# A change to a kernel

A Trainium2 kernel in Tile. Each change is traced through the code before it is run; then its result is given, and at the end why.

## The reference

~~~python
import math
import jax, jax.numpy as jnp
from jax import lax
import numpy as np
D_MODEL = 1024
BATCH = 1
SEQ = 512
DEPTH = 1
MEM_LEN = 256
EPS = 1e-6
S5_WIDTH = 512
S5_GROUP = 16
S5_GROUPS = S5_WIDTH // S5_GROUP
S5_STATE = 64
SGU_WIDTH = 1024
SGU_HEADS = 8
SGU_HEAD_DIM = SGU_WIDTH // SGU_HEADS
CHUNK = 128
XATTN_HEADS = 4
XATTN_HEAD_DIM = D_MODEL // XATTN_HEADS
D_FF = ((8 * D_MODEL // 3 + 255) // 256) * 256
OFF_U = S5_WIDTH
OFF_V = OFF_U + SGU_WIDTH
OFF_GA = OFF_V + SGU_WIDTH
OFF_GB = OFF_GA + D_MODEL
IN_COLS = OFF_GB + D_MODEL
kernel_name = "hybrid_s5_gmlp_gated_encoder"
def rms_norm(x, g):
    xf = x.astype(jnp.float32)
    y = xf * lax.rsqrt(jnp.mean(xf * xf, axis=-1, keepdims=True) + EPS)
    return (y * g.astype(jnp.float32)).astype(x.dtype)
def layer_norm(x, g, b):
    xf = x.astype(jnp.float32)
    mu = jnp.mean(xf, axis=-1, keepdims=True)
    xc = xf - mu
    y = xc * lax.rsqrt(jnp.mean(xc * xc, axis=-1, keepdims=True) + EPS)
    return (y * g.astype(jnp.float32) + b.astype(jnp.float32)).astype(x.dtype)
def _linear_recurrence(e1, e2):
    a1, b1 = e1
    a2, b2 = e2
    return a1 * a2, a2 * b1 + b2
def s5_scan(u, lam_re, lam_im, log_step, b_re, b_im, c_re, c_im, reverse):
    f32 = jnp.float32
    seq = u.shape[0]
    lam = lax.complex(lam_re.astype(f32), lam_im.astype(f32))
    step = jnp.exp(log_step.astype(f32))[:, None]
    lam_bar = jnp.exp(lam * step)
    b = lax.complex(b_re.astype(f32), b_im.astype(f32))
    b_bar = ((lam_bar - 1.0) / lam)[..., None] * b
    bu = jnp.einsum('gpc,lbgc->lbgp', b_bar, u.astype(jnp.complex64))
    a = jnp.broadcast_to(lam_bar[None, None], (seq, 1) + lam_bar.shape)
    _, states = lax.associative_scan(_linear_recurrence, (a, bu), axis=0, reverse=reverse)
    c = lax.complex(c_re.astype(f32), c_im.astype(f32))
    return jnp.einsum('gcp,lbgp->lbgc', c, states).real
def s5_branch(xa, lam_re, lam_im, log_step, b_re, b_im, c_re, c_im, d, w_glu):
    f32 = jnp.float32
    bsz, seq, _ = xa.shape
    u = xa.astype(f32).reshape(bsz, seq, S5_GROUPS, S5_GROUP).transpose(1, 0, 2, 3)
    y = d.astype(f32).reshape(S5_GROUPS, S5_GROUP) * u
    for direction, reverse in ((0, False), (1, True)):
        y = y + s5_scan(u, lam_re[direction], lam_im[direction], log_step[direction],
                        b_re[direction], b_im[direction], c_re[direction], c_im[direction],
                        reverse)
    y = jax.nn.gelu(y.transpose(1, 0, 2, 3).reshape(bsz, seq, S5_WIDTH))
    y = y * jax.nn.sigmoid(y @ w_glu.astype(f32))
    return y.astype(xa.dtype)
def sgu_branch(zu, zv, ln_g, ln_b, w_s, bias):
    bsz, seq, _ = zu.shape
    zu = jax.nn.gelu(zu)
    zv = layer_norm(jax.nn.gelu(zv), ln_g, ln_b)
    zv = zv.reshape(bsz, seq // CHUNK, CHUNK, SGU_HEADS, SGU_HEAD_DIM)
    sv = jnp.einsum('hts,bnshd->bnthd', w_s, zv) + bias.T[None, None, :, :, None]
    return zu * sv.reshape(bsz, seq, SGU_WIDTH)
def memory_cross_attention(hn, memn, w_q, w_k, w_v, w_o):
    bsz, seq, _ = hn.shape
    q = (hn @ w_q).reshape(bsz, seq, XATTN_HEADS, XATTN_HEAD_DIM)
    k = (memn @ w_k).reshape(bsz, MEM_LEN, XATTN_HEADS, XATTN_HEAD_DIM)
    v = (memn @ w_v).reshape(bsz, MEM_LEN, XATTN_HEADS, XATTN_HEAD_DIM)
    s = jnp.einsum('blhd,bmhd->bhlm', q, k).astype(jnp.float32) * (XATTN_HEAD_DIM ** -0.5)
    p = jax.nn.softmax(s, axis=-1).astype(v.dtype)
    o = jnp.einsum('bhlm,bmhd->blhd', p, v).reshape(bsz, seq, D_MODEL)
    return o @ w_o
def swiglu(hn, w_gate, w_up, w_down):
    return (jax.nn.silu(hn @ w_gate) * (hn @ w_up)) @ w_down
def setup_inputs(seed: int = 0) -> dict:
    key = jax.random.key(seed)
    ks = iter(jax.random.split(key, 40))
    f32 = jnp.float32
    def nrm(shape, scale):
        return jax.random.normal(next(ks), shape, f32) * scale
    def gain(shape):
        return 1.0 + nrm(shape, 0.02)
    L, G, P, C, H = DEPTH, S5_GROUPS, S5_STATE, S5_GROUP, SGU_HEADS
    n_idx = jnp.arange(P, dtype=f32)
    lam_re = -0.5 + nrm((L, 2, G, P), 0.01)
    lam_im = math.pi * n_idx + nrm((L, 2, G, P), 0.01)
    log_step = jax.random.uniform(next(ks), (L, 2, G), f32, math.log(1e-3), math.log(1e-1))
    return {
        "x": nrm((BATCH, SEQ, D_MODEL), 1.0),
        "mem": nrm((BATCH, MEM_LEN, D_MODEL), 1.0),
        "mix_norm_g": gain((L, D_MODEL)),
        "w_in": nrm((L, D_MODEL, IN_COLS), D_MODEL ** -0.5),
        "s5_lam_re": lam_re,
        "s5_lam_im": lam_im,
        "s5_log_step": log_step,
        "s5_b_re": nrm((L, 2, G, P, C), (2 * C) ** -0.5),
        "s5_b_im": nrm((L, 2, G, P, C), (2 * C) ** -0.5),
        "s5_c_re": nrm((L, 2, G, C, P), (2 * P) ** -0.5),
        "s5_c_im": nrm((L, 2, G, C, P), (2 * P) ** -0.5),
        "s5_d": nrm((L, S5_WIDTH), 1.0),
        "s5_w_glu": nrm((L, S5_WIDTH, S5_WIDTH), S5_WIDTH ** -0.5),
        "sgu_ln_g": gain((L, SGU_WIDTH)),
        "sgu_ln_b": nrm((L, SGU_WIDTH), 0.02),
        "sgu_w": nrm((L, H, CHUNK, CHUNK), 0.5 * CHUNK ** -0.5),
        "sgu_bias": 1.0 + nrm((L, H, CHUNK), 0.02),
        "w_proj_a": nrm((L, S5_WIDTH, D_MODEL), S5_WIDTH ** -0.5),
        "w_proj_b": nrm((L, SGU_WIDTH, D_MODEL), SGU_WIDTH ** -0.5),
        "w_out": nrm((L, D_MODEL, D_MODEL), D_MODEL ** -0.5),
        "xattn_norm_g": gain((L, D_MODEL)),
        "mem_norm_g": gain((D_MODEL,)),
        "w_q": nrm((L, D_MODEL, D_MODEL), D_MODEL ** -0.5),
        "w_k": nrm((L, D_MODEL, D_MODEL), D_MODEL ** -0.5),
        "w_v": nrm((L, D_MODEL, D_MODEL), D_MODEL ** -0.5),
        "w_xo": nrm((L, D_MODEL, D_MODEL), D_MODEL ** -0.5),
        "ffn_norm_g": gain((L, D_MODEL)),
        "w_gate": nrm((L, D_MODEL, D_FF), D_MODEL ** -0.5),
        "w_up": nrm((L, D_MODEL, D_FF), D_MODEL ** -0.5),
        "w_down": nrm((L, D_FF, D_MODEL), D_FF ** -0.5),
        "final_norm_g": gain((D_MODEL,)),
    }
def reference(x, mem, mix_norm_g, w_in, s5_lam_re, s5_lam_im, s5_log_step, s5_b_re, s5_b_im,
              s5_c_re, s5_c_im, s5_d, s5_w_glu, sgu_ln_g, sgu_ln_b, sgu_w, sgu_bias,
              w_proj_a, w_proj_b, w_out, xattn_norm_g, mem_norm_g, w_q, w_k, w_v, w_xo,
              ffn_norm_g, w_gate, w_up, w_down, final_norm_g):
    memn = rms_norm(mem, mem_norm_g)
    h = x
    for i in range(DEPTH):
        n = rms_norm(h, mix_norm_g[i])
        proj = n @ w_in[i]
        xa = proj[..., :OFF_U]
        zu = proj[..., OFF_U:OFF_V]
        zv = proj[..., OFF_V:OFF_GA]
        gate_a = jax.nn.sigmoid(proj[..., OFF_GA:OFF_GB])
        gate_b = jax.nn.sigmoid(proj[..., OFF_GB:])
        ya = s5_branch(xa, s5_lam_re[i], s5_lam_im[i], s5_log_step[i], s5_b_re[i], s5_b_im[i],
                       s5_c_re[i], s5_c_im[i], s5_d[i], s5_w_glu[i])
        yb = sgu_branch(zu, zv, sgu_ln_g[i], sgu_ln_b[i], sgu_w[i], sgu_bias[i])
        merged = gate_a * (ya @ w_proj_a[i]) + gate_b * (yb @ w_proj_b[i])
        h = h + merged @ w_out[i]
        h = h + memory_cross_attention(rms_norm(h, xattn_norm_g[i]), memn,
                                       w_q[i], w_k[i], w_v[i], w_xo[i])
        h = h + swiglu(rms_norm(h, ffn_norm_g[i]), w_gate[i], w_up[i], w_down[i])
    return rms_norm(h, final_norm_g)
_drawn_inputs = setup_inputs
def setup_inputs(seed=0):
    import zlib
    import numpy as np
    out = dict(_drawn_inputs(seed))
    spreads = {}
    factors = {'mix_norm_g': 4.973,
     's5_lam_re': 64.0,
     's5_lam_im': 27.456,
     's5_log_step': 27.8,
     's5_b_re': 38.816,
     's5_b_im': 38.68,
     's5_c_re': 38.816,
     's5_c_im': 38.144,
     'sgu_ln_g': 8.0,
     'sgu_ln_b': 8.0,
     'sgu_bias': 7.868,
     'xattn_norm_g': 8.0,
     'mem_norm_g': 8.0,
     'ffn_norm_g': 16.855,
     'final_norm_g': 7.673}
    for name, (base, spread) in spreads.items():
        noise = np.random.default_rng([zlib.crc32(name.encode()), seed]).standard_normal(out[name].shape)
        drawn = base * np.exp(spread * noise) if base else spread * noise
        out[name] = __import__('jax').numpy.asarray(drawn.astype(out[name].dtype))
    for name, factor in factors.items():
        out[name] = (out[name] * factor).astype(out[name].dtype)
    return out
~~~

## The kernel

This version passes the check below. Parts that the changes do not touch are left out, as marked.

~~~python
import math
from contextlib import ExitStack
import concourse.bass as bass
import concourse.tile as tile
from concourse import mybir
from concourse._compat import with_exitstack
from concourse.masks import make_identity
F32 = mybir.dt.float32
F32R = mybir.dt.float32r
AF = mybir.ActivationFunctionType
ALU = mybir.AluOpType
AX = mybir.AxisListType
PSUM = bass.MemoryType.PSUM
DRAM = bass.MemoryType.DRAM
P = 128
D = 1024
T = 512
NT = T // P
KD = D // P
M = 256
NM = M // P
# ... lines 22 to 24 left out
C = 16
# ... lines 26 to 36 left out
NCH = T // Q
# ... lines 38 to 45 left out
def hybrid_layer_kernel(
    ctx: ExitStack,
# ... lines 48 to 50 left out
    w_proj_a, w_proj_b, w_out, xattn_norm_g, mem_norm_g, w_q, w_k, w_v, w_xo,
    ffn_norm_g, w_gate, w_up, w_down, final_norm_g,
    out,
):
    nc = tc.nc
    x, mem, out = x[0], mem[0], out[0]
    w_in, w_glu, w_proj_a, w_proj_b, w_out = w_in[0], s5_w_glu[0], w_proj_a[0], w_proj_b[0], w_out[0]
    w_q, w_k, w_v, w_xo = w_q[0], w_k[0], w_v[0], w_xo[0]
    w_gate, w_up, w_down = w_gate[0], w_up[0], w_down[0]
    cp = ctx.enter_context(tc.tile_pool(name="const", bufs=1))
    wp = ctx.enter_context(tc.tile_pool(name="weights", bufs=3))
    sp = ctx.enter_context(tc.tile_pool(name="slots", bufs=1))
    np_ = ctx.enter_context(tc.tile_pool(name="norm", bufs=2))
    dp = ctx.enter_context(tc.tile_pool(name="scratch", bufs=1, space=DRAM))
    pm = ctx.enter_context(tc.tile_pool(name="pmain", bufs=5, space=PSUM))
    pa = ctx.enter_context(tc.tile_pool(name="paux", bufs=3, space=PSUM))
    def bank(name):
# ... lines 68 to 76 stand in the diff
        halved[0] = hi, lo
        return hi
    pinned, halved = [False], [None]
    in_order = tc.keep_in_program_order
    LOADS, SPLITS, FAR = 3, 2, 7
# ... lines 82 to 95 stand in the diff
        tc.add_manual_dep(ins.ins, first.ins.name, mybir.DependencyInfo(
            mybir.DependencyClass.NoSync, mybir.DependencyReason.DATA), reason="order of the casts")
    APART = (48, 112)
    def halves_at(t, k, n, off):
        return tuple(t[:, i * k * n + o:(i + 1) * k * n + o].rearrange("p (k n) -> p k n", k=k)
                     for i, o in enumerate(off))
    sums_pool = [None]
    def sums_place(i, k, n, off=(0, 0)):
        return halves_at(sums_pool[0].tile([P, 2 * k * n + 128], F32R, tag=f"s{i}", name=f"s{i}", bufs=1), k, n, off)
# ... lines 105 to 111 stand in the diff
            for i in range(0, k, k // parts):
                ins = nc.sync.dma_start(got["raw"][:, i:i + k // parts], block(w, kb + i, k // parts, c0, n))
# ... lines 114 to 127 stand in the diff
    stp, powers = [None], []
    scratch, begun_sums = [None], {}
    def plan_unit(w, c0, ordered=False, lazy=False, borrow=False):
        kh = KD // 2
        b = lambda i, j: block(w, i * kh, kh, c0 + 256 * j, 256)
        r = {}
        def fresh(nm):
            if borrow and nm == "b21":
                r[nm] = scratch[0].rearrange("p a (b c) -> p (a b) c", c=256)
                return r[nm]
            r[nm] = (wp if nm == "b11" else stp[0]).tile([P, kh, 256], F32, tag="raw" if nm == "b11" else nm,
                                                         name=nm, bufs=3 if nm == "b11" else 2)
            return r[nm]
        def plain(nm, src):
            def f():
                ins = nc.sync.dma_start(fresh(nm), src)
                if ordered:
                    in_order(ins)
            return f
        def onto(nm, src):
            def f():
                add = nc.gpsimd.dma_start(r[nm], src, accum_op=ALU.add)
                if ordered and len(powers) >= NT:
# ... lines 151 to 155 left out
        def make(nm, *then):
            def f():
                ops = halves(r[nm])
                if then and not lazy:
                    tt(*then)
                return ops
            return f
        def sixth():
            ops = make("t", "b11", "t", "b11", ALU.subtract)()
# ... lines 165 to 167 left out
        if lazy:
            for q, then in ((6, ("t", "t", "b22", ALU.add)), (7, ("b11", "t", "b11", ALU.subtract)),
                            (4, ("t", "t", "b21", ALU.add))):
                begun_sums[q] = lambda x=then: in_order(nc.vector.tensor_tensor(r[x[0]], r[x[1]], r[x[2]], x[3]))
        return {q: ((w, c0, q), loads, made) for q, loads, made in (
            (1, [(4, plain("b11", b(0, 0)))], make("b11")),
            (2, [(4, plain("b21", b(1, 0)))], make("b21")),
            (5, [(7, plain("t", b(0, 0))), (5, onto("t", b(0, 1))), (5, plain("b22", b(1, 1)))],
             make("t", "t", "t", "b22", ALU.add)),
            (6, [], sixth),
            (7, [], make("b11")),
            (4, [], make("t")),
            (3, [], make("b22")))}
    PSRC = {1: (0, 0), 2: (1, 0), 3: (1, 1)}
    def pair_block(w, i, j, n):
        return block(w, i * KD // 2, KD // 2, 512 * n + 256 * j, 256)
# ... lines 184 to 186 left out
    def plan_pair(w, sums, early):
        ahead, spare = (LOADS, 0) if early else (LOADS + 1, 2)
        for b, (q, n) in enumerate( ((1, 0), (5, 0), (2, 0), (6, 0), (1, 1), (7, 0), (2, 1), (4, 0)) + (
                ((6, 1), (3, 0)) if early else ((3, 0), (6, 1))) + ((7, 1), (5, 1), (4, 1), (3, 1))):
            got = {}
            def load(q=q, n=n, got=got, other=b % (3 + spare) > 2):
                got["raw"] = (xsp[0] if other else wp).tile([P, KD // 2, 256], F32, tag="xs" if other else "raw",
                                                           name="wraw", bufs=2 if other else 3)
                nc.sync.dma_start(got["raw"], pair_block(w, *PSRC[q], n) if q in PSRC else sums[q, n])
            plan.append(((w, 512 * n, q), [(ahead, load)], lambda got=got: halves(got.pop("raw"))))
    msum = {q: dp.tile([P, KD // 2, 256], F32, name=f"msum{q}") for q in (4, 5, 6, 7)}
    def mixed_block(i, j):
        return block((w_gate, w_up)[j], i * KD // 2, KD // 2, FS, 256)
    def plan_mixed():
        def entry(q, tag, ahead):
            got = {}
            def load():
                got["raw"] = (wp if tag == "raw" else stp[0]).tile([P, KD // 2, 256], F32, tag=tag, name="wraw",
                                                                   bufs=3 if tag == "raw" else 2)
                in_order(nc.sync.dma_start(got["raw"], mixed_block(*PSRC[q]) if q in PSRC else msum[q]))
            def make():
                ops = halves(got.pop("raw"), 1 if q == 1 else None)
                if q == 1:
                    behind(cast[0], xo_cast[0])
                return ops
            return (w_gate, FS, q), [(ahead, load)], make
        return {q: entry(q, tag, ahead) for q, tag, ahead in (
            (1, "raw", 4), (2, "b21", 4), (5, "t", 7), (6, "b22", 5), (7, "raw", 5), (4, "b21", 5), (3, "b22", 4))}
    def plan_units(units, down):
        made = [plan_mixed()] + [plan_unit(*u, ordered=i < 2, lazy=i == 0, borrow=i == 1) for i, u in enumerate(units[1:])]
        plan.extend(made[n][q] for n, q in LEAD)
        for i, m in list(enumerate(made))[2:]:
            nx = made[i + 1] if i + 1 < len(made) else {}
            between = [nx[1]] if nx else down[:1]
            plan.extend([m[5], m[6]] + between + [m[7], nx[2] if nx else down[1], m[4], m[3]])
        plan.extend(down[2:])
# ... lines 223 to 225 left out
    def down_block(i, jc, c):
        row, k = (4 * c + 2 * i, 2) if c < CHUNKS - 1 else (NF - 2 + i, 1)
        return block(w_down, row, k, 512 * (1 - jc), 512)
    def down_sum(q, c):
        return dsum[q][:, 2 * c:min(2 * c + 2, NF // 2), :]
    def plan_sums(places):
        jobs = []
        pairs = {5: ((0, 0), (0, 1)), 7: ((0, 1), (1, 1)), 6: (None, (1, 1)), 4: (None, (1, 0))}
        for w, sums, qs in ((w_proj_b, bsum, (5, 7, 6)), (w_q, qsum, (5,)), (w_proj_b, bsum, (4,)), (w_q, qsum, (7, 6, 4))):
            for q in qs:
                first, more = pairs[q]
                for n in range(2):
                    jobs.append((sums[q, n], sums[q + (-1 if q == 6 else 2), n] if first is None else
                                 pair_block(w, *first, n), pair_block(w, *more, n)))
        for q, i, jc, more in ((5, 0, 0, lambda c: down_block(0, 1, c)), (7, 0, 1, lambda c: down_block(1, 1, c)),
                               (6, 1, 1, lambda c: down_sum(5, c)), (4, 1, 0, lambda c: down_sum(6, c))):
            for c in range(CHUNKS):
                jobs.append((down_sum(q, c), down_block(i, jc, c), more(c)))
        for q in (5, 7, 6, 4):
            first, more = pairs[q]
            jobs.append((msum[q], msum[q + (-1 if q == 6 else 2)] if first is None else mixed_block(*first), mixed_block(*more)))
        assert len(jobs) == len(places)
# ... lines 248 to 253 stand in the diff
                got = {}
                def load(q=q, c=c, got=got):
                    src = down_block(*DSRC[q], c) if q in DSRC else down_sum(q, c)
                    got["raw"] = wp.tile([P, 2, 512], F32, tag="raw", name="wraw", bufs=3)[:, :src.shape[1]]
                    nc.sync.dma_start(got["raw"], src)
                def make(q=q, c=c, got=got):
                    make_tokens(q, c)
                    return halves(got.pop("raw"))
                entries.append(((w, q, c), [(LOADS, load)], make))
    plan_tok(w_in, OFF_V, KD, parts=2)
    for c0 in range(0, SW, 256):
        plan_feat(w_in, c0, KD)
    plan_tok(w_in, OFF_V + 512, KD)
    first_copy = len(plan)
    for c0 in range(0, D, 256):
        plan_feat(w_in, OFF_GA + c0, KD)
    for c0 in range(0, GW, 256):
        plan_feat(w_in, OFF_U + c0, KD)
    for c0 in range(0, D, 256):
        plan_feat(w_in, OFF_GB + c0, KD)
    plan_pair(w_proj_b, bsum, True)
    for c0 in range(0, SW, 256):
# ... lines 276 to 285 stand in the diff
    plan_tok(w_xo, 0, KD)
    xo_cast = []
    for i in range(4):
        plan_block(w_xo, 2 * i, 2, 512, 512, place=(None, None, 2, 4)[i], ordered=True,
                   then=xo_cast.append if i == 1 else None)
    FS = 2560
    UNITS = [(w_gate, FS)] + [(w, c0) for c0 in range(0, FS, 512) for w in (w_gate, w_up)]
    LEAD = ((0, 1), (1, 1), (0, 2), (2, 1), (1, 2), (2, 2), (0, 5), (1, 5), (0, 6), (1, 6), (0, 7), (1, 7), (0, 4), (0, 3),
            (1, 4), (1, 3))
    down_tokens, down_plan = [], []
# ... lines 296 to 304 stand in the diff
        used_w[0] += 1
        assert len(plan[i][0]) == len(key) and plan[i][0][1:] == key[1:] and plan[i][0][0] is key[0]
        for j in range(i, min(i + FAR + 1, len(plan))):
            begin(j, i)
            if j - 1 >= len(tiles) and j - 1 <= i + SPLITS:
                split_w(j - 1)
        for j in range(len(tiles), min(i + SPLITS + 1, len(plan))):
            split_w(j)
        tile_, tiles[i] = tiles[i], None
        return tile_
    def begin(j, i):
        loads = plan[j][1]
        while loads and j - loads[0][0] <= i:
            loads.pop(0)[1]()
    def load_raw(j):
        begin(j, j)
    def split_w(j):
        tiles.append(plan[j][2]())
    def little(a, b):
        return nc.tensor.matmul(aux("idle")[0:16, 0:16], a[:, 0:16], b[:, 0:16], start=True, stop=True)
    def mm3(ps, a, b, start, stop, free=False, turn=False, parted=False):
        for i, (x, y) in enumerate(((0, 0), (0, 1), (1, 0))):
            m = nc.tensor.matmul(ps, a[x], b[y], start=start and i == 0, stop=stop and i == 2, skip_group_check=free)
            if turn:
                in_order(m)
            if parted and i < 2:
                if i:
                    behind(m, idle)
                else:
                    idle = little(a[0], b[0])
                    behind(idle, m)
    def feat(w, c0, act, nk, evac, n=T, kpt=4, parts=1, ps=None, part=None):
        if part is not None:
            for kb in range(0, nk, kpt):
                feat_block(ps, (kb,) + next_w(w, kb, kpt, c0, 256), act, nk, kpt, part[0], not part[1])
                tick(2.6)
# ... lines 341 to 344 left out
        ps = ps or [bank("pf0"), bank("pf1")]
        ws = []
        for kb in range(0, nk, kpt):
            ws.append((kb,) + next_w(w, kb, kpt, c0, 256))
            if parts == 1:
                feat_block(ps, ws.pop(), act, nk, kpt, slice(0, n))
                tick(5.2 * n / T)
        for i in range(parts if parts > 1 else 0):
            for x in ws:
                feat_block(ps, x, act, nk, kpt, slice(i * n // parts, (i + 1) * n // parts))
            tick(5.2 * len(ws) / parts)
        for j in range(2):
            evac(c0 // P + j, j, ps[j][:, :n])
    def feat_block(ps, x, act, nk, kpt, tsl, fresh=True):
        kb, hi, lo = x
        for j in range(2):
            cs = slice(j * P, (j + 1) * P)
            for k in range(kpt):
                kk = kb + k
                mm3(ps[j][:, tsl], (hi[:, k, cs], lo[:, k, cs]), (act[0][:, kk, tsl], act[1][:, kk, tsl]),
                    kk == 0 and fresh, kk == nk - 1, not fresh)
    RATE = 0.8
    def tokm(w, c0, act, nk, evac, ntok=NT, last=2, kpt=2, cut=None, t0=0, parted=False):
        toks = range(t0, t0 + ntok)
        ps = {t: bank(f"pt{t - t0}") for t in toks}
        nw = nk // kpt
        held = []
        full = slice(0, 512)
        for wi in range(nw):
            hi, lo = next_w(w, wi * kpt, kpt, c0, 512)
            held.append((wi, hi, lo))
            if wi < nw - last:
                todo, held = held, []
                for t in toks:
                    end = cut is not None and t == ntok - 1 and wi == nw - last - 1
                    tok_block(ps[t], t, todo, act, kpt, full, wi == 0, end)
                    if end:
                        cut(None, ps[t])
                tick(1.3 * ntok)
        for t in toks:
            if cut is not None and t == ntok - 1:
                for i in range(2):
                    p = aux("pcut", (P, 256))
                    tok_block(p, t, held, act, kpt, slice(256 * i, 256 * i + 256), True, True)
                    cut(i, p)
            else:
                tok_block(ps[t], t, held, act, kpt, full, nw == last, True, parted=parted and t == toks[-1])
                evac(t, ps[t])
            tick(1.3 * len(held))
    def tok_block(ps, t, ws, act, kpt, cs, first, final, turn=False, parted=False):
        tsl = slice(t * P, (t + 1) * P)
        for i, (wi, hi, lo) in enumerate(ws):
            for k in range(kpt):
                kk = wi * kpt + k
# ... lines 399 to 411 left out
    def tick(us=5.2):
        side["now"] += us / 5.2
        run_due()
        side["credit"] = min(side["credit"] + us * side["rate"], us)
        while side["credit"] > 0.0 and side["gen"] is not None:
            try:
                used = next(side["gen"])
            except StopIteration:
                side["gen"] = None
                return
            if used is None:
                side["credit"] = 0.0
                return
            side["credit"] -= used
    def gain(src, name, late=False):
# ... lines 427 to 437 left out
    def sum_sq(dst, src, sq=None, bias=0.0):
        if sq is None:
            sq = np_.tile([P, 512], F32, tag="ev", name="sq", bufs=2)
        act = nc.scalar.activation(sq[:, :src.shape[-1]], src, AF.Square, bias=bias, accum_out=dst)
        if pinned[0]:
            in_order(act)
# ... lines 444 to 451 left out
    HALF = (slice(0, 512), slice(512, 1024))
# ... lines 453 to 457 left out
    def rms_scale(src, g, dst, ss=None):
# ... lines 459 to 461 left out
    def turn_halves(src, part=(0, 1)):
# ... lines 463 to 469 left out
    def to_feat(src, hi, lo, tsl, full=None, skip=None, part=(0, 1), copied=False):
# ... lines 471 to 480 left out
    xsp = [None]
    def norm_feat(src, g, hi, lo, tsl, ss=None, full=None, skip=None):
        xs = xsp[0].tile([P, D], F32, tag="xs", name="xs", bufs=2)
# ... lines 484 to 486 left out
    NEAR, AWAY = {"A": 0, "B": 0, "C": 16, "D": 0, "E": 16}, {"A": 48, "B": 48, "C": 0, "D": 48, "E": 0}
    def slot(tag, shape, dt, name, place=NEAR):
        n = math.prod(shape[1:])
        t = sp.tile([P, KD * T + ROOM[tag]], dt, tag=tag, name=name)[:, place[tag]:place[tag] + n]
        return t.rearrange("p (a b c) -> p a b c", a=shape[1], b=shape[2]) if len(shape) == 4 else (
            t.rearrange("p (a b) -> p a b", a=shape[1]))
    def token_slot(name, place=NEAR):
        return tuple(slot(tag, (P, KD, T), F32R, name, place) for tag in "BC")
# ... lines 495 to 518 left out
    first_w = {i: [wp.tile([P, 2, 512], F32R, tag=n, name=f"w{n}", bufs=3) for n in ("hi", "lo")] for i in range(3)}
    def first_products(t, w, k):
        ts = slice(t * P, (t + 1) * P)
        kk = 2 * w + k
        hi, lo = first_w[w]
        mm3(pt[t], (xn_hi[:, kk, ts], xn_lo[:, kk, ts]), (hi[:, k], lo[:, k]), kk == 0, False, turn=pinned[0])
    def first_rows():
        sums, roots, facs, turned = {}, {}, {}, {}
        raw = [plan[i][3].pop("raw") for i in range(3)]
# ... lines 528 to 542 left out
        def sc(t, q):
            xs = xt[:, t, HALF[q]]
# ... lines 545 to 552 left out
        def hi(t, q):
            in_order(nc.scalar.copy(feat_part(xn_hi, t, q), turned[t, q]))
        def lo(t, q):
# ... lines 556 to 571 left out
        for step in ORDER.split():
# ... lines 573 to 588 left out
    def s5_setup():
# ... lines 590 to 600 left out
        for i, src in enumerate((s5_lam_re, s5_lam_im)):
            nc.sync.dma_start(lrows[G * i:G * i + G], src[0].rearrange("d g p -> g d p"))
        ps = aux("plam", (P, 2, G))
# ... lines 604 to 608 left out
        for c0 in range(0, C, C // 2):
# ... lines 610 to 614 left out
        for i, src in enumerate((s5_c_re, s5_c_im)):
# ... lines 616 to 635 left out
        a, rho, th, n, sn, hs, cs = (small() for _ in range(7))
# ... lines 637 to 645 left out
        A_.activation(hs, th, AF.Sin, scale=0.5)
# ... lines 647 to 649 left out
        t0, t1 = small(), small()
# ... lines 651 to 670 left out
        for src in (pr, pi):
# ... lines 672 to 981 left out
        xa = np_.tile([P, Q, NCH], F32, tag="ev", name="xa", bufs=2)
        nc.scalar.copy(xa, ps.rearrange("p (n l) -> p l n", l=Q)[:, ::-1, :])
        nc.sync.dma_start(ud[m * P:(m + 1) * P], xa)
    for c0 in range(0, SW, 256):
# ... lines 986 to 991 left out
    def layer_norm(t):
        nm, ss, ms, r = (np_.tile([P, 1 + (k == "ss")], F32, tag=k, name=k, bufs=2) for k in ("nm", "ss", "ms", "r"))
# ... lines 994 to 1031 left out
    gad = dp.tile([KD, P, T], F32, name="gad")
    def ga_evac(m, j, ps):
        z = np_.tile([P, T], F32, tag="ev", name="gas", bufs=2)
# ... lines 1035 to 1042 left out
    for c0 in range(OFF_GA, OFF_GB, 256):
# ... lines 1044 to 1047 left out
        ps = bank("psv")
# ... lines 1049 to 1057 left out
    K0, K1, T0, T1 = slice(0, 4), slice(4, 8), slice(0, 256), slice(256, 512)
    zf = []
    def zu_evac(m, j, ps):
        h = m - OFF_U // P
        if h < 4:
            if j == 0:
                zf.append(np_.tile([P, 2, T], F32, tag="gain", name="zf", bufs=2))
            z, ts = zf[-1][:, j, :], T0
        else:
            z, ts = np_.tile([P, T], F32, tag="ev", name="zu", bufs=2), slice(0, T)
# ... lines 1068 to 1074 left out
        t = np_.tile([P, 2, 256], F32, tag="ev", name="s3", bufs=2)
        nc.vector.tensor_tensor(t, zf[i][:, :, T0], zf[i][:, :, T1], ALU.subtract)
        split(yb_hi[:, k, T1], yb_lo[:, k, T1], t)
    for c0 in range(OFF_U, OFF_V, 256):
        feat(w_in, c0, xn, KD, zu_evac)
    def product(ps, u, q, start, ops):
        hi, lo = next_w(u[0], u[1], q)
# ... lines 1082 to 1099 left out
        t = np_.tile([P, 2, 256], F32, tag="ev", name=name, bufs=2)
        nc.scalar.copy(t, x)
        return t
    def minus(x, t):
        nc.vector.tensor_tensor(t, x, t, ALU.subtract)
        return t
    part = slot("A", (P, KD, T), F32, "part")
    def gb_evac(m, j, ps):
        in_order(nc.scalar.activation(part[:, m - OFF_GB // P, :], ps, AF.Sigmoid))
    bops = {q: (yb_hi[:, ks, ts], yb_lo[:, ks, ts])
            for q, ks, ts in ((1, K0, T0), (2, K1, T0), (7, K0, T1), (4, K1, T1))}
    def pair_sum(i):
        lw = slice(2 * i + 4, 2 * i + 6)
        z0, z1 = zf[i][:, :, T0], zf[i][:, :, T1]
        for yb_ in yb:
            nc.vector.tensor_tensor(z1, z1, yb_[:, lw, T1].bitcast(F32), ALU.subtract)
        nc.vector.tensor_tensor(z0, z1, z0, ALU.subtract)
    def last_sum(i):
        k, lw, z0 = slice(2 * i, 2 * i + 2), slice(2 * i + 4, 2 * i + 6), zf[i][:, :, T0]
        for yb_ in yb:
            nc.vector.tensor_tensor(z0, z0, yb_[:, lw, T0].bitcast(F32), ALU.add)
        split(bops[3][0][:, k], bops[3][1][:, k], z0)
    for i in range(2):
        later(1 + 1.5 * i, lambda i=i: pair_sum(i))
    for c0 in range(0, D, 256):
        feat(w_in, OFF_GB + c0, xn, KD, gb_evac)
    s12 = slot("C", (P, 4, 4, 256), F32R, "s12", AWAY)
    s4 = slot("B", (P, 2, 4, 256), F32R, "s4", AWAY)
    bops[5], bops[6], bops[3] = (s12[:, 0], s12[:, 1]), (s12[:, 2], s12[:, 3]), (s4[:, 0], s4[:, 1])
    for q, ts in ((5, T1), (6, T0)):
        for i in range(2):
            k = slice(2 * i, 2 * i + 2)
            split(bops[q][0][:, k], bops[q][1][:, k], zf[i][:, :, ts])
    def gated(n, f, ts, src):
        dst = part[:, 4 * n + 2 * f:4 * n + 2 * f + 2, ts]
# ... lines 1135 to 1142 left out
    gated(0, 0, T0, bv)
# ... lines 1144 to 1147 left out
    b_product(x1, 1, 1, True)
    v1 = seed(x1)
    store_outputs(1)
    for i in range(2):
        last_sum(i)
    b_product(bx, 0, 7)
    u3 = kept(bx, "u3")
    b_product(v1, 1, 2)
    store_outputs(1)
    gated(1, 0, T0, v1)
    gated(0, 1, T1, minus(bq, u3))
    b_product(bx, 0, 4)
    gated(0, 0, T1, bx)
    b_product(x1, 1, 6)
    u1 = zf[0][:, :, T0]
    nc.scalar.copy(u1, x1)
# ... lines 1164 to 1175 stand in the diff
    gated(0, 1, T0, minus(bq, u2))
    b_product(x1, 1, 7)
    u3 = kept(x1, "u3")
    for m in range(4):
        in_order(nc.scalar.copy(yg_hi[:, m, :], ygt[:, m, :]))
        nc.vector.tensor_tensor(yg_lo[:, m, :], ygt[:, m, :], yg_hi[:, m, :].bitcast(F32), ALU.subtract)
    bq = unit_bank("bq")
    b_product(bq, 1, 5, True)
    gated(1, 1, T1, minus(bq, u3))
    b_product(x1, 1, 4)
# ... lines 1186 to 1193 stand in the diff
        nc.vector.tensor_tensor(z2.rearrange("p n l -> p l n"), ps.rearrange("p (l n) -> p l n", l=Q),
                                ygt[:, m, :].rearrange("p (l n) -> p l n", l=Q), ALU.mult)
        split(ya_hi[:, m, :], ya_lo[:, m, :], z2.rearrange("p n l -> p (n l)"))
# ... lines 1197 to 1226 stand in the diff
        nc.sync.dma_start(mt, mem[t * P:(t + 1) * P, :])
        later(0.5, lambda: mem_scale(t, mt))
    def mem_scale(t, mt):
        rms_scale(mt, g_mem, mt)
# ... lines 1231 to 1239 stand in the diff
            nc.vector.tensor_tensor(h[:, t, HALF[half]], h[:, t, HALF[half]], ps, ALU.add)
            sum_sq(hss[:, layer, t, half:half + 1], h[:, t, HALF[half]])
            if half == 1:
                fin(t, hss[:, layer, t, :])
            elif fin0 is not None:
                fin0(t)
        return f
# ... lines 1247 to 1255 stand in the diff
    vts = []
    def k_evac(m, j, ps):
        split(kt_hi[:, m, :], kt_lo[:, m, :], ps)
    def v_evac(half):
        def f(t, ps):
            if not vts:
                vt = ap_.tile([P, 2, NM, D], F32R, tag="vt", name="vt", bufs=1)
                vts.extend((vt[:, 0], vt[:, 1]))
            vt_hi, vt_lo = vts
            cs = slice(half * 512, half * 512 + 512)
            split(vt_hi[:, t, cs], vt_lo[:, t, cs], ps)
        return f
    hops = {q: (hn_hi[:, ks, ts], hn_lo[:, ks, ts])
            for q, ks, ts in ((1, K0, T0), (2, K1, T0), (7, K0, T1), (4, K1, T1))}
    sd, se = (sp.tile([P, KD * T + ROOM[tag]], F32R, tag=tag, name="hs" + tag.lower()) for tag in "DE")
    part_at = lambda t, i: t[:, i:i + 1024].rearrange("p (k n) -> p k n", k=4)
    hops[6], hops[5] = halves_at(sd, 4, 256, APART), halves_at(se, 4, 256, (0, 64))
    hops[3] = (part_at(sd, 2176 + APART[0]), part_at(se, 2048 + 64))
    def token_sums():
        h11, h12, h21, h22 = (hfull[:, k, t] for t in (T0, T1) for k in (K0, K1))
        for q, dst, x, y, op in ((5, h22, h21, h22, ALU.subtract), (7, h21, h11, h21, ALU.subtract),
                                 (6, h11, h22, h11, ALU.subtract), (3, h12, h12, h11, ALU.add)):
            nc.vector.tensor_tensor(dst, x, y, op)
            later(0.5 * len(sums), lambda q=q, dst=dst: split(*hops[q], dst))
            sums.append(q)
    sums = []
    later(2, token_sums)
    for c0 in range(0, D, 256):
        feat(w_k, c0, mn, KD, k_evac, n=M)
    for half in range(2):
        tokm(w_v, half * 512, mn, KD, v_evac(half), ntok=NM, parted=half == 1)
    qs = {}
    def query_part(hd, ts, src):
        if hd not in qs:
            qq = mq_tile("qq", 0).rearrange("p (h k t) -> p h k t", h=2, k=2)
            qs[hd] = (qq[:, 0], qq[:, 1])
        split(qs[hd][0][:, :, ts], qs[hd][1][:, :, ts], src)
    def scores(hd):
        q_hi, q_lo = qs.pop(hd)
        scale = XD ** -0.5
        prob = ap_.tile([P, NT, M], F32, tag="prob", name="prob", bufs=1) if hd % 2 == 0 else \
            np_.tile([P, NT, M], F32, tag="gain", name="prob", bufs=2)
        for i in range(2):
            ps = bank("psc").rearrange("p (t m) -> p t m", t=2)
            for tt in range(2):
                t = 2 * i + tt
                tsl = slice(t * P, (t + 1) * P)
                for k in range(2):
                    mm3(ps[:, tt, :], (q_hi[:, k, tsl], q_lo[:, k, tsl]),
                        (kt_hi[:, 2 * hd + k, :], kt_lo[:, 2 * hd + k, :]), k == 0, k == 1)
            mx, nm, sm, rs = (ap_.tile([P, 2], F32, tag=k, name=k, bufs=4) for k in ("mx", "nm", "sm", "rs"))
            nc.vector.tensor_reduce(mx, ps, AX.X, ALU.max)
            nc.vector.tensor_scalar(nm, mx, -scale, None, ALU.mult)
            for tt in range(2):
                nc.scalar.activation(prob[:, 2 * i + tt, :], ps[:, tt, :], AF.Exp, bias=nm[:, tt:tt + 1],
                                     scale=scale, accum_out=sm[:, tt:tt + 1])
            nc.vector.reciprocal(rs, sm)
            for tt in range(2):
                nc.vector.tensor_scalar(prob[:, 2 * i + tt, :], prob[:, 2 * i + tt, :], rs[:, tt:tt + 1], None, ALU.mult)
        return prob
    def turn(hd, prob):
        p_hi, p_lo = pts[hd] = tuple(ap_.tile([P, NM, T], F32R, tag=n, name=n, bufs=2) for n in ("p_hi", "p_lo"))
# ... lines 1318 to 1323 left out
        for mt, ps in enumerate(banks):
            split(p_hi[:, mt, :], p_lo[:, mt, :], ps.rearrange("p t m -> p (t m)"))
    def values(hd, p_hi, p_lo, parts=(0, 1), turn=False):
# ... lines 1327 to 1333 left out
    def query_product(ps, n, q, start=False):
# ... lines 1335 to 1384 left out
    ps = {t: bank(f"pt{t}") for t in range(NT)}
# ... lines 1386 to 1412 left out
    fp = ff.enter_context(tc.tile_pool(name="ffn", bufs=1))
    sums_pool[0] = fp
    sx = ExitStack()
    stp[0] = sx.enter_context(tc.tile_pool(name="units", bufs=2))
    full = fp.tile([P, KD, T], F32, tag="full", name="full", bufs=1)
    scaled = {}
    def scale_row(t, ss):
        xs = scaled[t] = xsp[0].tile([P, D], F32, tag="xs", name="xs", bufs=2)
        rms_scale(h[:, t, :], g_f, xs, ss)
    def turn_row(t):
# ... lines 1423 to 1425 left out
        xs = scaled.pop(t)
        for q, ps in turn_halves(xs).items():
            nc.scalar.copy(full[:, 4 * q:4 * q + 4, t * P:(t + 1) * P], ps)
    fin = add_evac(1, 1, scale_row)
    held, ps = [], {}
    def first_blocks(t):
        ps[t] = bank(f"pt{t}")
# ... lines 1433 to 1457 left out
    def acts(unit, f):
        if unit < 4:
            return (a_up, a_lo_)[f][:, 2 * unit:2 * unit + 2, :]
        if not rest:
            rest.append(fp.tile([P, KD, T], F32, tag="full", name="rest", bufs=1))
# ... lines 1463 to 1469 left out
    def fifth_part(t, between=None):
# ... lines 1471 to 1473 left out
        hi, lo = (x[:, :, r] for x in ops[5])
# ... lines 1475 to 1497 left out
    def copied(x, name):
        t = stp[0].tile([P, 2, 256], F32, tag="u2", name="u2", bufs=2) if name == "u2" else \
            np_.tile([P, 2, 256], F32, tag="ev", name="u3", bufs=2)
# ... lines 1501 to 1549 left out
    made, last_job = {}, []
# ... lines 1551 to 1554 left out
    def make_tokens(q, c):
# ... lines 1556 to 1558 left out
        hi, lo = made[q, c] = sums_place((1, 2, 4)[len(made) % 3], 4, 256)
        f, ts = {1: (0, T0), 5: (0, T1), 6: (0, T1), 2: (1, T0), 7: (0, T0), 3: (1, T0), 4: (1, T1)}[q]
        for src, ks in token_pieces(f, ts, c):
# ... lines 1562 to 1571 left out
    def rows_product(ps, q, c, ops_, ts, cs, start, stop, turn=False):
        hi, lo = ops_
        a = made[q, c // 2]
        for t in ts:
            tsl = slice(t * P, (t + 1) * P)
            for k in range(hi.shape[1]):
                kk = 2 * (c % 2) + k
# ... lines 1579 to 1581 left out
    def down_product(ps, q, start, chunks=range(CHUNKS)):
# ... lines 1583 to 1646 left out
    def finish(t):
        half = 1 - early[t]
# ... lines 1649 to 1669 left out
    def write(t, r):
        rows = out[t * P:(t + 1) * P]
        cs, hs = HALF[early[t]], HALF[1 - early[t]]
# ... lines 1673 to 1685 left out
        in_order(nc.scalar.activation(x, x, AF.Copy, scale=r))
# ... lines 1687 to 1689 left out
    def onto_h(ps, t0, half, op):
        for t in range(2):
            hs = h[:, t0 + t, HALF[half]]
# ... lines 1693 to 1741 left out
_OUTS = [((1, 512, 1024), "float32")]
def kernel(**inputs):
# ... lines 1744 to 1750 left out
    for name in _INS:
        a = _np.ascontiguousarray(inputs[name])
        arrays[f"in_{name}_dram"] = a
        args.append(nc.dram_tensor(f"in_{name}_dram", a.shape, _mybir.dt.from_np(a.dtype), kind="ExternalInput").ap())
    for i, (shape, dtype) in enumerate(_OUTS):
        dt = _mybir.dt.from_np(_np.dtype(dtype))
        args.append(nc.dram_tensor(f"out_{i}_dram", shape, dt, kind="ExternalOutput").ap())
# ... lines 1758 to 1760 left out
    got = tuple(r.results[0][f"out_{i}_dram"] for i in range(len(_OUTS)))
    return got[0]
~~~

## The check

Each version is built for the chip and then run in the instruction-level simulator with its race detector on. The run must end, and the outputs must be finite and agree with the reference within bounds. A version can fail by a data race, a semaphore race, a deadlock, NaN or inf, wrong values, a read of memory that it has not written, or a refusal by the build. The simulator fills memory that was never written with NaN and refuses most reads of bytes that still belong to an earlier tile. Tile gives a tile its slot at its first write; tiles of one tag take their slots in the order in which the code first writes them, while other ready work may be reordered; a deadlock over slots is found when the kernel is built.

## Change 1, to the kernel above

~~~diff
--- before.py
+++ after.py
@@ -68,9 +68,9 @@
         return pm.tile([P, 512], F32, tag="mm", name=name)
     def aux(name, shape=(P, 512)):
         return pa.tile(list(shape), F32, tag="aux", name=name)
-    def split(dst_hi, dst_lo, src):
+    def split(dst_hi, dst_lo, src, by=None):
         hi = nc.scalar.copy(dst_hi, src)
-        lo = nc.vector.tensor_tensor(dst_lo, src, dst_hi.bitcast(F32), ALU.subtract)
+        lo = (by or nc.vector).tensor_tensor(dst_lo, src, dst_hi.bitcast(F32), ALU.subtract)
         if pinned[0]:
             in_order(hi)
             in_order(lo)
@@ -82,14 +82,14 @@
     plan, tiles = [], []
     def block(w, kb, k, c0, n):
         return w[kb * P:(kb + k) * P, c0:c0 + n].rearrange("(k p) c -> p k c", p=P)
-    def halves(src, place=None):
+    def halves(src, place=None, by=None):
         _, k, n = src.shape
         if place is None:
             hi = wp.tile([P, k, n], F32R, tag="hi", name="whi", bufs=3)
             lo = wp.tile([P, k, n], F32R, tag="lo", name="wlo", bufs=3)
         else:
             hi, lo = sums_place(place, k, n)
-        cast[0] = split(hi, lo, src)
+        cast[0] = split(hi, lo, src, by)
         return hi, lo
     cast = [None]
     def behind(ins, first):
@@ -105,7 +105,7 @@
     def align(pool):
         pad = pool.tile([P, 48], F32, name="pad", bufs=1)
         nc.gpsimd.memset(pad, 0.0)
-    def plan_block(w, kb, k, c0, n, place=None, ordered=False, then=None, parts=1):
+    def plan_block(w, kb, k, c0, n, place=None, ordered=False, then=None, parts=1, by=None):
         got = {}
         def load():
             got["raw"] = wp.tile([P, k, n], F32, tag="raw", name="wraw", bufs=3)
@@ -114,14 +114,14 @@
                 if ordered:
                     in_order(ins)
         def make():
-            made = halves(got.pop("raw"), place)
+            made = halves(got.pop("raw"), place, by)
             if then is not None:
                 then(cast[0])
             return made
         plan.append(((w, kb, k, c0, n), [(LOADS, load)], make, got))
-    def plan_feat(w, c0, nk, kpt=4):
+    def plan_feat(w, c0, nk, kpt=4, by=(None, None)):
         for kb in range(0, nk, kpt):
-            plan_block(w, kb, kpt, c0, 256)
+            plan_block(w, kb, kpt, c0, 256, by=by[kb // kpt])
     def plan_tok(w, c0, nk, kpt=2, parts=1):
         for kb in range(0, nk, kpt):
             plan_block(w, kb, kpt, c0, 512, parts=parts if kb < 2 * kpt else 1)
@@ -248,6 +248,29 @@
         for (dst, src, more), (j, step) in zip(jobs, places):
             plan[j][1].append((0, lambda d=dst, x=src: tc.keep_in_program_order(nc.sync.dma_start(d, x))))
             plan[j + step][1].append((0, lambda d=dst, x=more: nc.gpsimd.dma_start(d, x, accum_op=ALU.add)))
+    OUT = (1, 2, 5, 6, 3, 7, 4)
+    oraw = {}
+    def out_block(i, jc, c):
+        return block(w_out, 4 * i + 2 * c, 2, 512 * (1 - jc), 512)
+    def out_load(i, jc, c):
+        in_order(nc.sync.dma_start(oraw[i, jc, c], out_block(i, jc, c)))
+    def out_first_sums():
+        for c in range(2):
+            nc.gpsimd.tensor_tensor(oraw[0, 1, c], oraw[0, 0, c], oraw[0, 1, c], ALU.add)
+        for c in range(2):
+            nc.gpsimd.tensor_tensor(oraw["s", c], oraw[1, 1, c], oraw[0, 1, c], ALU.add)
+    def plan_out():
+        for q in OUT:
+            for c in range(2):
+                def make(q=q, c=c):
+                    src = {1: (0, 0, c), 2: (1, 0, c), 5: (0, 1, c), 6: ("s", c), 3: (1, 1, c), 7: (0, 0, c), 4: (1, 0, c)}[q]
+                    made = halves(oraw[src], by=nc.gpsimd if c and q in OUT[3:] else None)
+                    if q == 1:
+                        nc.gpsimd.tensor_tensor(oraw[src], oraw["s", c], oraw[src], ALU.subtract)
+                    elif q == 2:
+                        nc.gpsimd.tensor_tensor(oraw[src], oraw["s", c], oraw[src], ALU.add)
+                    return made
+                plan.append(((w_out, q, c), [], make))
     def plan_down(w, make_tokens, entries):
         for q in DOWN:
             for c in range(CHUNKS):
@@ -276,10 +299,9 @@
         plan_feat(w_glu, c0, SW // P)
     for c0 in range(0, D, 256):
         plan_feat(w_proj_a, c0, SW // P)
-    for half in range(2):
-        plan_tok(w_out, half * 512, KD)
+    plan_out()
     for c0 in range(0, D, 256):
-        plan_feat(w_k, c0, KD)
+        plan_feat(w_k, c0, KD, by=(None, nc.gpsimd))
     for half in range(2):
         plan_tok(w_v, half * 512, KD)
     plan_pair(w_q, qsum, False)
@@ -296,9 +318,9 @@
     plan_down(w_down, lambda q, c: down_tokens[0](q, c), down_plan)
     plan_units(UNITS, down_plan)
     plan_sums([(5, 3), (7, 3), (9, 2), (13, 5), (14, 5), (16, 4)] + [(18 + 2 * i, 3) for i in range(8)] +
-              [(51 + 2 * i, 2) for i in range(4)] + [(85 + 3 * i, 3) for i in range(3)] +
-              [(95 + 2 * i, 2) for i in range(3)] + [(122 + 4 * i, 4) for i in range(16)] +
-              [(60, 2), (61, 3), (66, 4), (97, 2)])
+              [(57 + 3 * i, 4) for i in range(4)] + [(91 + 3 * i, 3) for i in range(3)] +
+              [(101 + 2 * i, 2) for i in range(3)] + [(128 + 4 * i, 4) for i in range(16)] +
+              [(68, 3), (70, 3), (72, 4), (103, 2)])
     used_w = [0]
     def next_w(*key):
         i = used_w[0]
@@ -1164,12 +1186,16 @@
     finish_side()
     store_outputs(NO)
     s5.close()
-    mgx = ExitStack()
-    mgp = mgx.enter_context(tc.tile_pool(name="merge", bufs=1))
-    align(mgp)
-    yg_hi = mgp.tile([P, 4, T], F32R, name="yg_hi")
-    yg_lo = mgp.tile([P, 4, T], F32R, name="yg_lo")
-    ygt = mgp.tile([P, 4, T], F32, name="ygt")
+    at = ExitStack()
+    xsp[0] = ctx.enter_context(tc.tile_pool(name="xs", bufs=2))
+    align(xsp[0])
+    ap_ = at.enter_context(tc.tile_pool(name="attn", bufs=1))
+    def mq_tile(name, off):
+        return ap_.tile([P, KD * M + 64], F32R, tag="mq", name=name, bufs=2)[:, off:off + KD * M]
+    yg_hi, yg_lo = (mq_tile(nm, off).rearrange("p (m t) -> p m t", m=4) for nm, off in (("yg_hi", 0), ("yg_lo", 64)))
+    shift = ap_.tile([P, APART[0]], F32, name="shift")
+    nc.gpsimd.memset(shift, 0.0)
+    ygt = ap_.tile([P, KD, T], F32, tag="vt", name="ygt", bufs=1)[:, 0:4]
     for m in range(4):
         nc.gpsimd.dma_start(ygt[:, m, :], yd[m].rearrange("p l n -> p (l n)"))
     b_product(bq, 0, 3)
@@ -1186,8 +1212,8 @@
     gated(1, 0, T1, x1)
     b_product(bq, 1, 3)
     gated(1, 1, T0, minus(bq, u1))
-    ya_hi = mgp.tile([P, 4, T], F32R, name="ya_hi")
-    ya_lo = mgp.tile([P, 4, T], F32R, name="ya_lo")
+    ya = slot("B", (P, KD, T), F32R, "ya")
+    ya_hi, ya_lo = ya[:, 0:4], ya[:, 4:8]
     def glu_evac(m, j, ps):
         nc.scalar.activation(ps, ps, AF.Sigmoid)
         z2 = np_.tile([P, NCH, Q], F32, tag="ev", name="glu2", bufs=2)
@@ -1197,30 +1223,44 @@
     for c0 in range(0, SW, 256):
         feat(w_glu, c0, (yg_hi, yg_lo), 4, glu_evac)
     g_mem, g_x = gain(mem_norm_g, "g_mem", True), gain(xattn_norm_g[0], "g_x", True)
+    gat = {}
+    gate_pairs = ap_.tile([P, 4, T], F32, tag="kt_hi", name="gat")
+    last_raw = ap_.tile([P, 2, 1024], F32, tag="kt_lo", name="oraw")
+    gat[2] = ap_.tile([P, 2, T], F32, tag="prob", name="gat2", bufs=1)
+    for c in (0, 1, 3):
+        gat[c] = gate_pairs[:, 2 * (c % 3):2 * (c % 3) + 2]
+    def gate_load(c):
+        in_order(nc.sync.dma_start(gat[c], gad[2 * c:2 * c + 2].rearrange("m p t -> p m t")))
+    cut = lambda t: t.rearrange("p (k n) -> p k n", k=2)
+    sum_raw = slot("C", (P, 4, 1024), F32, "osum")
+    for c in range(2):
+        oraw[0, 1, c], oraw["s", c], oraw[1, 1, c] = cut(sum_raw[:, c]), cut(sum_raw[:, 2 + c]), cut(last_raw[:, c])
+        for i, tag in enumerate(("p_hi", "p_lo")):
+            oraw[i, 0, c] = ap_.tile([P, 2, 512], F32, tag=tag, name="oraw", bufs=2)
+    for step in ("g0", (0, 0, 0), "g1", (0, 0, 1), (0, 1, 0), (0, 1, 1), "g2", (1, 1, 0), (1, 1, 1), (1, 0, 0), (1, 0, 1)):
+        gate_load(int(step[1])) if isinstance(step, str) else out_load(*step)
     mg_hi = slot("E", (P, KD, T), F32R, "mg_hi")
     mg_lo = slot("D", (P, KD, T), F32R, "mg_lo")
-    gat = {}
-    for c in range(KD // 2):
-        gat[c] = mgp.tile([P, 2, T], F32, tag="gat", name="gat", bufs=3)
-        in_order(nc.sync.dma_start(gat[c], gad[2 * c:2 * c + 2].rearrange("m p t -> p m t")))
+    mgf = ap_.tile([P, KD, T], F32, tag="vt", name="mgf", bufs=1)
+    m11, m12, m21, m22 = (mgf[:, k, t] for t in (T0, T1) for k in (K0, K1))
     def pa_evac(m, j, ps):
-        z = np_.tile([P, T], F32, tag="ev", name="mg", bufs=2)
+        z = mgf[:, m, :]
         nc.vector.tensor_tensor(z, ps, gat[m // 2][:, j, :], ALU.mult)
         nc.vector.tensor_tensor(z, z, part[:, m, :], ALU.add)
-        split(mg_hi[:, m, :], mg_lo[:, m, :], z)
+        ts = T0 if m < 4 else slice(0, T)
+        split(mg_hi[:, m, ts], mg_lo[:, m, ts], z[:, ts])
+        if m == 1:
+            gate_load(3)
+        if m in (5, 7):
+            k = slice(m - 5, m - 3)
+            nc.gpsimd.tensor_tensor(m22[:, k], m21[:, k], m22[:, k], ALU.subtract)
+            split(mg_hi[:, k, T1], mg_lo[:, k, T1], m22[:, k])
+    out_first_sums()
     for c0 in range(0, D, 256):
         feat(w_proj_a, c0, (ya_hi, ya_lo), 4, pa_evac)
-    mgx.close()
-    at = ExitStack()
-    xsp[0] = ctx.enter_context(tc.tile_pool(name="xs", bufs=2))
-    align(xsp[0])
-    ap_ = at.enter_context(tc.tile_pool(name="attn", bufs=1))
     h = slot("A", (P, NT, D), F32, "h")
     for t in range(NT):
         nc.sync.dma_start(h[:, t, :], x[t * P:(t + 1) * P, :])
-    hn_hi, hn_lo = token_slot("hn", AWAY)
-    def mq_tile(name, off):
-        return ap_.tile([P, KD * M + 64], F32R, tag="mq", name=name, bufs=2)[:, off:off + KD * M]
     mn_hi, mn_lo = (mq_tile(nm, APART[0]).rearrange("p (k t) -> p k t", k=KD) for nm in ("mn_hi", "mn_lo"))
     def mem_norm(t):
         mt = xsp[0].tile([P, D], F32, tag="xs", name="mt", bufs=2)
@@ -1231,9 +1271,6 @@
         later(1, lambda: to_feat(mt, mn_hi, mn_lo, slice(t * P, (t + 1) * P)))
     for t in range(NM):
         later(0.2 + t, lambda t=t: mem_norm(t))
-    shift = ap_.tile([P, APART[0]], F32, name="shift")
-    nc.gpsimd.memset(shift, 0.0)
-    hfull = ap_.tile([P, KD, T], F32, tag="vt", name="hfull", bufs=1)
     hss = cp.tile([P, 3, NT, 2], F32, name="hss")
     def add_evac(half, layer, fin, fin0=None):
         def f(t, ps):
@@ -1247,9 +1284,54 @@
     def feat_norm(g, hi, lo, full=None, skip=False):
         return lambda t, ss: norm_feat(h[:, t, :], g, hi, lo, slice(t * P, (t + 1) * P), ss, full,
                                        0 if skip and t >= 2 else None)
-    mg = (mg_hi, mg_lo)
-    for half in range(2):
-        tokm(w_out, half * 512, mg, KD, add_evac(half, 0, feat_norm(g_x, hn_hi, hn_lo, hfull, True)))
+    MGS = {1: (0, 0), 2: (4, 0), 5: (0, 256), 6: (0, 0), 3: (4, 0), 7: (0, 256), 4: (4, 256)}
+    def out_product(ps, q, start):
+        kb, t0 = MGS[q]
+        for c in range(2):
+            hi, lo = next_w(w_out, q, c)
+            for t in range(2):
+                ts = slice(t0 + t * P, t0 + t * P + P)
+                for k in range(2):
+                    kk = kb + 2 * c + k
+                    mm3(ps[t], (mg_hi[:, kk, ts], mg_lo[:, kk, ts]), (hi[:, k], lo[:, k]),
+                        start and c == k == 0, c == k == 1, True)
+            tick(2.7)
+    def onto_rows(ps, t0, half, op=ALU.add, done=False):
+        for t in range(t0, t0 + 2):
+            hs = h[:, t, HALF[half]]
+            nc.vector.tensor_tensor(hs, hs, ps[t - t0], op)
+            if done:
+                sum_sq(hss[:, 0, t, half:half + 1], hs)
+    ox, ov, oq = [bank(f"ox{t}") for t in range(2)], [bank(f"ov{t}") for t in range(2)], [bank("oq0"), aux("oq1")]
+    nc.gpsimd.tensor_tensor(m21, m11, m21, ALU.subtract)
+    out_product(ox, 1, True)
+    for t in range(2):
+        nc.scalar.copy(ov[t], ox[t])
+    nc.gpsimd.tensor_tensor(m22, m22, m11, ALU.subtract)
+    out_product(ov, 2, False)
+    split(mg_hi[:, K0, T0], mg_lo[:, K0, T0], m22)
+    onto_rows(ov, 0, 1, done=True)
+    nc.gpsimd.tensor_tensor(m12, m12, m22, ALU.add)
+    out_product(oq, 5, True)
+    split(mg_hi[:, K1, T0], mg_lo[:, K1, T0], m12)
+    onto_rows(oq, 2, 0)
+    out_product(ox, 6, False)
+    split(mg_hi[:, K0, T1], mg_lo[:, K0, T1], m21)
+    onto_rows(ox, 0, 0, ALU.subtract)
+    out_product(oq, 3, False)
+    onto_rows(oq, 0, 0, done=True)
+    hfull = ap_.tile([P, KD, T], F32, tag="vt", name="hfull", bufs=1)
+    hn_hi, hn_lo = token_slot("hn", AWAY)
+    normed = feat_norm(g_x, hn_hi, hn_lo, hfull, True)
+    for t in range(2):
+        normed(t, hss[:, 0, t, :])
+    out_product(ox, 7, False)
+    onto_rows(ox, 2, 0, ALU.subtract, True)
+    onto_rows(ox, 2, 1)
+    out_product(oq, 4, True)
+    onto_rows(oq, 2, 1, done=True)
+    for t in range(2, 4):
+        normed(t, hss[:, 0, t, :])
     mn = (mn_hi, mn_lo)
     kt_hi = ap_.tile([P, KD, M], F32R, name="kt_hi")
     kt_lo = ap_.tile([P, KD, M], F32R, name="kt_lo")
~~~

### Trace

1. Hunks in order.
- `split`, `halves`, `plan_block` and `plan_feat` gain `by`, the engine of the lo subtract.
- `plan_out` adds 14 entries for w_out, which own no raw loads.
- `plan_feat(w_k…)` sends its second block's lo to GpSimd.
- `plan_sums` places move.
- The `merge` pool goes; `xs` and `attn` open earlier. yg lives in `mq`, ygt in `vt`, ya in slot B.
- Gates take tags `kt_hi` and `prob`. w_out raws take `kt_lo`, `p_hi`, `p_lo` and slot C.
- `pa_evac` writes `mgf` and a first difference.
- Two `tokm` calls become seven `out_product` calls on ox, ov, oq (five `mm` banks, one `aux`).

2. Is the algebra right? A blocks are m11=(T0,K0), m12=(T0,K1), m21=(T1,K0), m22=(T1,K1). `512 * (1 - jc)` makes jc=0 the column half 1 and jc=1 half 0. `out_first_sums` gives oraw[0,1]=B11+B12 and oraw["s"]=B11+B12+B22. After q=1's cast, oraw[0,0]=s-B11=B12+B22. After q=2's cast, oraw[1,0]=s+B21. On the token side: A21-A22 (q5), A21-A22-A11 (q6), A12+A21-A22-A11 (q3), A11-A21 (q7), A22 (q4).

3. Expand the outputs. P1+P2 is C11, added to T0 half 1. P1+P6+P7 = A21B11 - A22(B11+B12+B22). Adding P4 gives A21B11+A22B21 = C21, which is `onto_rows(ox, 2, 1)` plus `onto_rows(oq, 2, 1)`. P5 minus that same sum gives A21B12+A22B22 = C22, which is `onto_rows(oq, 2, 0)` and then ox with `ALU.subtract`. C12 = P3+P5-P1-P6, which is ox subtracted and then oq added on rows 0..1, half 0. All four blocks agree.

4. Are the operands in the places that `MGS` names? q1 reads K0,T0, which `ts = T0 if m < 4` wrote. q2 reads K1,T0 and q4 reads K1,T1, both split at full T for m≥4. q5 reads K0,T1, written at m=5 (k 0:2) and m=7 (k 2:4). At m=5, mgf rows 4 and 5 were already split before `m22[:, k]` is overwritten. K0,T0 is rewritten after q1, K1,T0 after q2, K0,T1 after q5. m21 becomes m11-m21 only after pa_evac has used it, and m11 is never overwritten. The values hold.

5. Can a w_out cast run before its raw exists? Plan counts: 4, 8, 12, 20, 28, 36, 50, 52 (glu), 56 (proj_a), 70 (out), 78, 86, 100, 108. `SPLITS` is 2, so entry 56 is made at next_w(54), the third proj_a block. `oraw` and `out_first_sums()` precede that loop. During glu (50, 51) only entries up to 53 are made. oraw[0,0] is added into oraw[0,1] before q1 overwrites it, by code order. Key `(w_out, q, c)` matches `next_w(w_out, q, c)`. Closed.

6. Places: 6+8+4+3+3+16+4 = 44. With NF=22 and six chunks, jobs are 16+24+4 = 44. The 14 entries replace 8, so the shift is 6, and 85, 95 and 122 became 91, 101 and 128. The last two of the first 16 jobs are qsum 4, at 57 and 60 with adds at 61 and 64, well before w_q begins at 86. msum5 is stored at 68 and added at 71; msum6 reads it at 72. msum6 is added at 76 and read at 103; msum4's add at 105 precedes its load near 115. The appended jobs land in fresh `[]` lists and fire at i=j.

7. Sizes: `kt_hi` and `kt_lo` take 2048 words against KD*M=2048. `prob` takes 1024 against 1024, `p_hi` and `p_lo` 1024 with two buffers each, `vt` 4096 throughout. yg_lo occupies 64..2112 of the 2112-word `mq`. sum_raw is 4096, a slot's KD*T. The attention tags keep the sizes they need later anyway, and merge is gone, so growth is nil once the tags coincide. The `[P, KD, M]` kt tiles take their `name` as tag.

8. Lifetimes. Slot B: s4's last use is `b_product(bq, 1, 3)`, ahead of `ya = slot("B"…)`. Slot C: s12 serves q5 and q6, ending before sum_raw. hn takes B and C at `normed(0)`, after out_product(oq, 3), whose second next_w is entry 65; entries up to 67 are made, so casts of "s" (62, 63) and of oraw[0,1] are behind it. mgf's last reads are the split of m21 and the m12 split, before hfull's first write. gat[3] overlays gat[0]: `if m == 1: gate_load(3)` comes after m=1's multiply, and Tile orders the overwrite.

9. Does the seed in ov survive? `nc.scalar.copy(ov[t], ox[t])` is followed by matmuls without start. The Trainium skill's page on PSUM says such a matmul adds only where the written bit is set, and ScalarE leaves the bits alone. The last eight `mm` tiles are pf0/pf1 of w_proj_a, each written over 512 columns and 128 partitions with start on the first product only. That leaves all bits set in any bank they used. A fifth bank not reached by them would carry a unit or glu tile; unit tiles' flags are in left-out lines. ox keeps its bits from P1, and oq from P5; P4 starts afresh after its readers.

10. Slots in PSUM: ox, ov and oq0 use exactly five `mm` banks, oq1 one of three `aux`. Mem rows turn at about ticks 4 and 6, `normed` after tick 10. `turn_halves` is left out; with two aux banks left it can proceed. If it drew an `mm` bank it would get one once ov is read. No cycle appears: oq's later products do not depend on those turns.

11. xs slots: both mem tiles are scaled and turned before `normed(0)` is written, given the printed delays, so the third and fourth xs tiles wait only on earlier work. The in-order DMAs follow code order; gate_load(3) waits on DVE work whose inputs were loaded earlier.

12. GpSimd operands: new adds and lo subtracts touch only SBUF (oraw, mgf, wp tiles), never PSUM, as that page requires. Tile supplies the waits between consecutive GpSimd ops. `by[kb // kpt]` has indices 0 and 1 at most for KD=8.

13. Weighing: no fault found. The riskiest new access is the ScalarE seed of ov under accumulating matmuls, closed by `feat_block(ps, ws.pop(), act, nk, kpt, slice(0, n))` setting full banks just before. Left-out turn code and exact space stay the residual risk. The forecast is a pass.

Verdict before the run: it passes the check (chance of passing: 82 in 100).

### Result

The version passed the check.

## Why change 1 passed

A near version gave wrong values:

~~~text
output 0 (1, 512, 1024): relative error 1.157e-01 (under 2e-2 is asked for); farthest at (0, 301, 600): -8.870512008666992 for 3.7278528213500977
~~~

From that version to this one:

~~~diff
--- before.py
+++ after.py
@@ -1229,5 +1229,5 @@
     gat[2] = ap_.tile([P, 2, T], F32, tag="prob", name="gat2", bufs=1)
     for c in (0, 1, 3):
-        gat[c] = gate_pairs[:, 2 * (c % 2):2 * (c % 2) + 2]
+        gat[c] = gate_pairs[:, 2 * (c % 3):2 * (c % 3) + 2]
     def gate_load(c):
         in_order(nc.sync.dma_start(gat[c], gad[2 * c:2 * c + 2].rearrange("m p t -> p m t")))
~~~

The easiest break is the shared gate storage. `gate_pairs` holds two pairs for three gate blocks. `2 * (c % 3)` puts c=0 and c=3 at rows 0:2 and c=1 at rows 2:4. `gate_load(3)` is traced when `m == 1`, after both multiplies that read `gat[0]` (m=0 and 1). Tile orders that overwrite behind those reads and ahead of the reads at m=6 and 7.

With `c % 2`, c=3 would share rows 2:4 with c=1. The same `gate_load(3)` would then replace `gat[1]` before m=2 and 3 multiply by it. Those two evacuations would use gate rows 6 and 7 from `gad`, so merged features 256 to 511 would be wrong for every token, and w_out spreads them over all outputs. This fits finite values, relative error 1.157e-01, and no race: each access is ordered, but the wrong data is current. The differing lines are only these, so the cause is well pinned, though the message names no tile.

The deciding rule comes from the code: an overlay inside one tile is right only if the last read of the old content is traced before the new load. The seven-product algebra and the casts of `oraw` ahead of its in-place updates also hold.

The trace in hindsight. The forecast was right. Step 8 decided it: `gat[3]` overlays `gat[0]`, loaded after m=1's multiply. Step 6's "The appended jobs land in fresh `[]` lists" is false as a general statement: entries 56 to 69 have `[]`, as do some entries of `plan_unit`, but the jobs at 5, 70 or 91, for example, follow a `(LOADS, load)` or similar item in their list. They still fire at i=j.

Step 9 left a fifth bank open, and step 13's "closed by" claims more than step 9 showed. The pass settles the seed's bits for the simulated schedule only; on a chip, not run. Step 7's growth and step 10's `turn_halves` rested on left-out lines; the build and run settle space and slots. Step 11 also leaned on the left-out body of `norm_feat`.

To carry over. When several loads share parts of one tile by a modulo index, list which part each load replaces and check that every read of its previous content is traced before that load.
